# A change to a kernel

A Trainium2 kernel in raw Bass. Each change is traced through the code before it is run; then its result is given, and at the end why.

## The inputs

From the reference program:

~~~python
D_MODEL = 1024
BATCH = 1
SEQ = 1024
DEPTH = 2
NORM_EPS = 1e-6
D_FF = 4 * D_MODEL
QBLK = 128
NEG_INF = -1e30
FORCE_SCORE = 1e4
NUM_BUCKETS = 32
MAX_DISTANCE = 1024
LRU_WIDTH = D_MODEL // 2
LRU_BLOCKS = 8
LRU_BLOCK_DIM = LRU_WIDTH // LRU_BLOCKS
CONV_WIDTH = 4
LRU_C = 8.0
MLA_HEADS = 8
MLA_NOPE = 64
MLA_ROPE = 32
MLA_QK = MLA_NOPE + MLA_ROPE
MLA_V = 64
MLA_Q_RANK = 384
MLA_KV_RANK = 256
ROPE_THETA = 10000.0
HY_SPLITS = (LRU_WIDTH, LRU_WIDTH, MLA_Q_RANK, MLA_KV_RANK, MLA_ROPE)
HY_IN = sum(HY_SPLITS)
HY_OUT = LRU_WIDTH + MLA_HEADS * MLA_V
NSA_HEADS = 16
NSA_GROUPS = 2
NSA_HPG = NSA_HEADS // NSA_GROUPS
NSA_DK = 64
NSA_DV = 64
NSA_KV = NSA_GROUPS * NSA_DK
CMP_BLOCK = 32
CMP_STRIDE = 16
CMP_HIDDEN = 256
SLC_BLOCK = 64
SLC_TOPN = 8
WINDOW = 512
NSA_SPLITS = (NSA_HEADS * NSA_DK,) + (NSA_KV,) * 6 + (3 * NSA_HEADS,)
NSA_IN = sum(NSA_SPLITS)
NSA_OUT = NSA_HEADS * NSA_DV
N_EVEN = (DEPTH + 1) // 2
N_ODD = DEPTH // 2
~~~

The reference program's inputs, by name, type and shape:

~~~text
x: float32 [1, 1024, 1024]
rel_bias: float32 [32, 16]
norm_mix: float32 [2, 1024]
norm_mlp: float32 [2, 1024]
mlp_w1: float32 [2, 1024, 4096]
mlp_w2: float32 [2, 4096, 1024]
hy_w_in: float32 [1, 1024, 1696]
lru_conv_w: float32 [1, 4, 512]
lru_conv_b: float32 [1, 512]
lru_wa: float32 [1, 8, 64, 64]
lru_ba: float32 [1, 8, 64]
lru_wx: float32 [1, 8, 64, 64]
lru_bx: float32 [1, 8, 64]
lru_lambda: float32 [1, 512]
mla_q_norm: float32 [1, 384]
mla_kv_norm: float32 [1, 256]
mla_w_uq: float32 [1, 384, 768]
mla_w_ukv: float32 [1, 256, 1024]
mla_qn_q: float32 [1, 96]
mla_qn_k: float32 [1, 96]
hy_w_out: float32 [1, 1024, 1024]
nsa_w_in: float32 [1, 1024, 1840]
nsa_cmp_pos_k: float32 [1, 32, 64]
nsa_cmp_w1_k: float32 [1, 2048, 256]
nsa_cmp_w2_k: float32 [1, 256, 64]
nsa_cmp_pos_v: float32 [1, 32, 64]
nsa_cmp_w1_v: float32 [1, 2048, 256]
nsa_cmp_w2_v: float32 [1, 256, 64]
nsa_q_norm: float32 [1, 64]
nsa_k_norm: float32 [1, 3, 64]
nsa_w_out: float32 [1, 1024, 1024]
~~~

## The kernel

This version passes the check below. Parts that the changes do not touch are left out, as marked.

~~~python
from contextlib import ExitStack
import concourse.bass as bass
from concourse import mybir
F32 = mybir.dt.float32
F32R = mybir.dt.float32r
ALU = mybir.AluOpType
ACT = mybir.ActivationFunctionType
AX = mybir.AxisListType.X
P = 128
S = 1024
D = 1024
NT = S // P
KC = D // P
HALF = 512
# ... lines 15 to 50 left out
N_UP = 14
N_DOWN = 14
N_W = N_UP + N_DOWN
# ... lines 54 to 64 left out
def build_program(nc, xT, pieces, cst, sel, prm, gatew, relx, onehot, w1c, w2c, blkind, out):
    ctx = ExitStack()
    with ctx:
        base = (nc.sbuf_base + 63) // 64 * 64
        A0, A_W = 0, 14848
        B0 = A0 + A_W
        W0 = B0 + 16384
        G0 = W0 + 16384
        C0 = G0 + 4096
        def at(name, word, shape, dt=F32):
            return nc.alloc_sbuf_tensor_at(name, shape, dt, offset=base + 4 * word)
# ... lines 76 to 79 left out
        ps = ctx.enter_context(nc.psum_tensor("ps", [P, 8, HALF], F32))
# ... lines 81 to 111 left out
        hid_hi = [at("hid_hi0", A0 + 8192, [P, 4, HALF], F32R), at("hid_hi1", G0, [P, 4, HALF], F32R)]
        hid_lo = [at("hid_lo0", A0 + 10240, [P, 4, HALF], F32R), at("hid_lo1", G0 + 2048, [P, 4, HALF], F32R)]
        xsq = at("xsq", G0, [P, 2, S])
        xacc = at("xacc", G0 + 2048, [P, S])
        xrs = at("xrs", A0 + 10240, [P, S])
        xdiag = at("xdiag", A0 + 8192, [P, NT, P])
        NA, ND, NU, NQ = ([at("%s%d" % (n, k), o, [P] + shape) for k, o in enumerate((o1, o2))]
                          for n, o1, o2, shape in (("nah", G0, A0 + 13312, [HALF]), ("ndh", G0 + 512, A0 + 13824, [4, P]),
                                                   ("nuh", G0 + 1024, A0 + 8192, [2, HALF]),
                                                   ("nqh", G0 + 2048, A0 + 12288, [2, HALF])))
        U_hi = at("U_hi", B0, [P, KC, S], F32R)
        U_lo = at("U_lo", B0 + 8192, [P, KC, S], F32R)
        W_hi = at("W_hi", W0, [P, 4, PIECE], F32R)
        W_lo = at("W_lo", W0 + 8192, [P, 4, PIECE], F32R)
        W_hi0 = at("W_hi0", B0 + 14336, [P, PIECE], F32R)
        U_lo2 = at("U_lo2", A0 + 8192, [P, 2, S], F32R)
        W_raw = at("W_raw", W0 + 8192, [P, 4, PIECE])
        RING = [A0 + 8192 + 1024 * i for i in range(4)] + [G0 + 1024 * i for i in range(3)]
        RH = [at("RH%d" % i, o, [P, HALF], F32R) for i, o in enumerate(RING)]
        RL = [at("RL%d" % i, o + HALF, [P, HALF], F32R) for i, o in enumerate(RING)]
        RT = [at("RT%d" % i, o + HALF, [P, HALF]) for i, o in enumerate(RING)]
        RAW = [at("RAW%d" % k, o, [P, 4, HALF]) for k, o in enumerate((A0 + 12288, W0 + 6144))]
# ... lines 134 to 144 stand in the diff
        RHC = at("RHC", W0 + 13824, [P, HALF])
        U_raw = at("U_raw", B0 + 8192, [P, KC, S])
        U_rawh = at("U_rawh", B0, [P, KC, S])
        oh = at("oh", A0 + 11264, [33, ES_N + EW_N + 1120])
        esb = at("esb", A0 + 5120, [NH, ES_N + EW_N + 1120])
        rel = at("rel", A0 + 14336, [33, NH])
        lr = at("lr", A0, [P, LC, S])
        xg = at("xg", A0 + 4096, [P, LC, S])
        krope = at("krope", A0 + 8192, [32, S])
        kvlat = at("kvlat", A0 + 9216, [P, KVC, S])
        qlat = at("qlat", A0 + 11264, [P, QRC, S])
        gw = at("gw", A0 + 9216, [P, 2, LC, P])
        LX, LA, LI = ([at("%s%d" % (n, k), o + 1024 * j, [P, S]) for k, o in enumerate((G0, A0 + 4096))]
                      for j, n in enumerate(("xc", "lra", "lri")))
        lsq = at("lsq", G0 + 3072, [P, 2, HALF])
        lacc = at("lacc", A0 + 7168, [P, S])
        kr = at("kr", A0 + 14336, [P, NT, ROPE])
        krt = at("krt", A0 + 14592, [P, NT, ROPE])
        Q = at("Q", A0 + 4096, [P, NT, MH, MQK])
        K = at("K", B0, [P, NT, MH, MQK])
        V = at("V", B0 + 6144, [P, NT, MH * MV])
        kvl_hi = at("kvl_hi", G0, [P, KVC, S], F32R)
        kvl_lo = at("kvl_lo", G0 + 2048, [P, KVC, S], F32R)
# ... lines 168 to 173 left out
        MX = [at("MX%d" % k, o, [P, S]) for k, o in enumerate([G0 + 1024 * k for k in range(4)] + [W0 + 1024 * k for k in range(3)])]
        MT = [at("MT%d" % k, o, [P, S]) for k, o in enumerate((W0 + 3072, W0 + 9216, W0 + 10240, W0 + 11264))]
# ... lines 176 to 180 left out
        T4 = at("T4", G0, [P, 4, S])
        SQR = at("SQR", A0 + 14336, [P, 2, 2 * P])
        SQQ = at("SQQ", G0, [P, 2, HALF])
        W1C = [at("W1C%d" % k, W0 + 4096 + 8192 * (k % 2) + 2048 * (k // 2), [P, 8, CMP_HID]) for k in range(4)]
        TP = at("TP", A0 + 12288, [P, NG, 16, NCMP])
        HCT = at("HCT", G0 + 2048, [P, 4, 2, NCMP])
        W2C = at("W2C", G0 + 2560, [P, 2, 2, DK])
        CTMP = at("CTMP", G0 + 2816, [NCMP, NG, DK])
        GT = at("GT", G0 + 3072, [GATES, S])
# ... lines 190 to 194 left out
        MT16 = [at("MT16_%d" % k, o, [NSEL, S]) for k, o in enumerate((A0 + 13056, W0 + 12288))]
# ... lines 196 to 206 left out
        PT = [at("PT%d" % k, o, [P, S]) for k, o in enumerate((G0 + 3072, A0 + 12288, A0 + 13312, B0 + 14848))]
        PX = [at("PX%d" % k, o, [P, S]) for k, o in enumerate([W0 + 1024 * k for k in range(4)] + [G0 + 1024 * k for k in range(3)])]
        PTC = [at("PTC%d" % k, o, [NCMP, S]) for k, o in enumerate((W0 + 12288, G0 + 2048))]
# ... lines 210 to 214 left out
        STQ = at("STQ", G0, [P, 2, NT, 2, DK])
        PC = [at("PC%d" % k, o, [P, NT, NCMP]) for k, o in enumerate([W0 + 12288 + 2432 + 504 * k for k in range(3)]
                                                                     + [B0 + 14848, B0 + 14848 + 504])]
        PACC = at("PACC", G0 + 3072, [P, NG, NT, NCMP])
# ... lines 219 to 223 left out
        hm_d = dram("hm_d", [P, KC, S])
        hid_d = dram("hid_d", [N_UP, P, 7, HALF])
# ... lines 226 to 235 left out
        X_PARTS = ((0, 1), (1, 2), (2, 4), (4, 6), (6, 8))
        x_in = [sem("x_in%d" % k) for k in range(len(X_PARTS))]
# ... lines 238 to 247 left out
        sp_dve, sp_act = sem("softplus_dve"), sem("softplus_act")
# ... lines 249 to 252 left out
        m_rope, m_krope, m_up, m_upev = sem("krope_T"), sem("krope_in_K"), sem("up_ready"), sem("up_evac")
# ... lines 254 to 260 left out
        up_ready, up_free, sq_ok, hh, hl, dn_ready, dn_free = (
            sem("mlp_" + x) for x in "up_ready up_free sq hid_hi hid_lo down_ready down_free".split())
        class Again:
            def __init__(self, sem, base):
                self.sem, self.base = sem, base
            def at(self, n):
                return self.sem, self.base + n
        s_raw = Again(l_cv, 12)
        s_shi = Again(l_conv, 4)
        s_slo = Again(l_gate, 8)
        u_add = Again(l_sig, 8)
        u_hi = Again(l_tanh, 4)
        u_lod = Again(l_exp, 4)
        u_lop = Again(l_ix, 4)
        f_up = Again(l_aa, 4)
        f_copy = Again(l_t2, 4)
        f_hid = Again(l_mult, 4)
        f_relu = Again(l_b, 8)
        sq21 = Again(l_scan, 4)
        f_dn = Again(l_done, 4)
        f_ev = Again(m_g, 5)
        f_res = Again(m_hi, 5)
        q_hi = Again(m_lo, 5)
# ... lines 284 to 289 stand in the diff
        f_out = [Again(cst_in, 16), Again(ones_ok, 1)]
        q_in = [Again(b_ready, 7), Again(b_evac, 7)]
        out_done = sem("out_done")
        w_in, t4_in, ki_in = sem("cmp_w_in"), sem("cmp_T4_in"), sem("block_rows_in")
        c_tp, c_mm, c_gelu, c_out, c_sm, c_sd, c_gate = (
            sem("cmp_" + x) for x in "TP mm gelu out small sd gate".split())
        gd_in = sem("gains_in")
        k_sc, k_tr, k_hi, k_lo, k_cp, k_zero = (sem("nsa_k_" + x) for x in "scaled tr hi lo copied zero".split())
        q_zero = sem("q_rows_zero")
        cb_in = sem("cb_in")
        t_st, t_tr, t_hi, t_lo = (sem("q_" + x) for x in "staged T hi lo".split())
        t_sv = [sem("q_saved0"), sem("q_saved1")]
        e_qk, e_add, e_max, e_sub, e_exp, e_norm, e_acc, e_gated, e_tp, e_tpev, e_pv, e_o = (
            sem("c_" + x) for x in "qk add max sub exp norm acc gated tp tpev pv o".split())
        i_tp, i_tpev, i_mm, i_dve, i_mtr, i_mtrev, i_sv = (
            sem("imp_" + x) for x in "tp tpev mm dve mtr mtrev saved".split())
        a_in = [sem("head_q_in0"), sem("head_q_in1")]
        r_in = [sem("head_bias_in0"), sem("head_bias_in1")]
        x_qk, x_max, x_exp, x_ri, x_nm, x_t, x_cpa, x_cpv, x_pv, x_ev = (
            sem("attn_" + x) for x in "qk max exp rinv gated T copy_act copy_dve pv out".split())
        block = ctx.enter_context(nc.Block())
        MLP_UNITS = 2
        T0, T1 = slice(0, HALF), slice(HALF, S)
        U_SIDE = (((U_hi[:, 0:4, T0]), (U_lo[:, 0:4, T0])), (SH[0], SL[0]), (SH[1], SL[1]),
                  (U_hi[:, 4:8, T0], U_lo[:, 4:8, T0]), (SH[2], SL[2]), (U_hi[:, 0:4, T1], U_lo[:, 0:4, T1]),
                  (U_hi[:, 4:8, T1], U_lo[:, 4:8, T1]))
        def sub_tile(b, i):
            if b == 2:
                c, t = ((0, T1), (1, T1), (2, T1), (3, T1), (6, T0), (7, T0), (4, T1))[i]
                return U_hi[:, c, t], U_lo[:, c, t]
            if i in (0, 1, 6):
                c = (2 * i if i < 2 else 4) + b
                return U_hi[:, c, T0], U_lo[:, c, T0]
            k, c = (i - 2) // 2, (i - 2) % 2 * 2 + b
# ... lines 324 to 337 stand in the diff
            if q == 2:
                return f_up.at(7 * (14 * L + 14))
# ... lines 340 to 346 stand in the diff
        def unit_ready(L, n, i):
# ... lines 348 to 354 stand in the diff
            return RAW[n % 2][:, q, :].rearrange("p (k c) -> p k c", k=2)
        def ring(t, n):
            return t[:].rearrange("p (k c) -> p k c", k=4 if n < N_UP else 2)
        def units_in(L, n):
            return 16 * (14 * L + n // 2 + 1) + 16 * sum(m >= N_UP and m % 2 == n % 2 for m in range(n + 1)) + 16 * 7 * L
        def dram_piece(p):
            return p if p < P_IN1 else p - 4 + MLP_PIECES
        U_BANKS = ((4, 5, 6), (0, 1, 2))
        PROD_BANK = (0, 2, 0, 1, 0, 2, 0)
        D_BANKS = ((2, 3), (0, 1))
        def down_bank(d, i):
            return (D_BANKS[d % 2], (4, 5), (6, 7))[PROD_BANK[i]]
        EV = ((1, 2), (3, 4), (5, 6), (7, 7), (8, 9), (10, 10), (11, 11))
        def index(k, half):
            return 2 * k - 1 + half
        def out_bank(n):
            return n % 8 if n % 8 < 4 else 4 + n % 2
        def bank_user(n):
            return max(m for m in range(-1, n) if m < 0 or out_bank(m) == out_bank(n))
        Z1_BANKS = (0, 1, 2, 4, 5, 6, 7)
        def word(i):
# ... lines 376 to 399 left out
        M_NO = {x: n for n, x in enumerate(M_SEQ)}
# ... lines 401 to 445 left out
        def mlp_pe(pe, first_units, mm3, piece_read, pieces_read_now, sum_squares, spread, p0, layer):
            n0 = MLP_UNITS * layer
# ... lines 448 to 451 left out
            def up(n, s):
                for m in range(4):
                    if s == 0 and m % 2 == 0:
                        pe.wait_ge(ready, n * 2 + (p0 + 1 + m // 2))
                    pe.wait_ge(up_free, (n + n0) * 4 + m + 1)
# ... lines 457 to 460 left out
                    last.then_inc(up_ready, 1)
                    if s == 1 and m % 2 == 1:
                        piece_read()
            def down(n, s):
                pe.wait_ge(hl, (n + n0) * 4 + 6)
                for dc in range(KC):
# ... lines 467 to 477 left out
                    if n == MLP_UNITS - 1 and layer == 0 and dc == 0:
                        sum_squares(2, 0)
                    if n == MLP_UNITS - 1 and layer == 0 and dc == 2:
                        spread(2, 0)
            def fast_up(u):
                gu = N_UP * layer + u
                for i in range(7):
# ... lines 485 to 488 left out
                    if u == 1 and i == 0:
                        pe.wait_ge(up_free, 8 * layer + 12)
                    if i == 0 and u >= 2:
                        pe.wait_ge(*f_relu.at(gu - 1))
                    elif i == 1 and u >= 2:
                        pe.wait_ge(*f_hid.at(10 * (gu - 2) + 5))
                    elif i == 2:
                        pe.wait_ge(*f_copy.at(3 * gu + 1))
                    elif i == 3 and u >= 2:
                        pe.wait_ge(*f_hid.at(10 * (gu - 2) + 1))
                    elif i == 4:
                        pe.wait_ge(*f_copy.at(3 * gu + 3))
                    elif i == 6:
# ... lines 502 to 506 left out
                    last.then_inc(f_up.sem, 1)
            def fast_down(d):
                gd, n = N_DOWN * layer + d, N_UP + d
                for i in range(7):
                    pe.wait_ge(*unit_ready(layer, n, i))
                    if d % 2 == 0:
                        pe.wait_ge(*q_lo.at(sub_no(layer, d + 1, i)))
# ... lines 514 to 519 left out
                    elif i == 1 and d:
                        pe.wait_ge(*f_ev.at(11 * (gd - 1) + 10))
                    elif i == 3 and d:
# ... lines 523 to 527 left out
                            w = slice(k * 256 + m * P, k * 256 + (m + 1) * P)
                            a_hi, a_lo = sub_tile((d // 2 * 2 + k) % 3, i)
                            last = mm3(ps[:, down_bank(d, i)[m], :], RH[i][:, w], RL[i][:, w], a_hi, a_lo,
                                       k == 0 and i in (0, 1, 3), k == 1, i not in (0, 1, 3))
                        last.then_inc(f_dn.sem, 1)
            def up_bank(m):
                def operands(kc):
                    return (ps[:, m, :], *up_weights(m, kc), U_hi[:, kc, 0:HALF], U_lo[:, kc, 0:HALF])
                return operands
            pe.wait_ge(ready, p0 + 2)
            pe.wait_ge(up_free, 4 * n0 + 4)
            first_units([up_bank(m) for m in range(4)], up_ready, n_lo, KC * index(k, 0),
                        {1: lambda: sum_squares(k, 1), 3: lambda: spread(k, 1)})
            pe.wait_ge(n_lo, KC * (index(k, 1) + 1))
            up(1, 1)
            for u in range(N_UP):
                fast_up(u)
            for d in range(N_DOWN):
                fast_down(d)
            pe.wait_ge(*f_ev.at(11 * N_DOWN * (layer + 1)))
            down(0, 0)
            down(1, 1)
# ... lines 550 to 561 stand in the diff
                    act.wait_ge(used, P_MLP0 + 1 + (P_MLP1 - P_MLP0) * L)
                if j == 3:
                    act.wait_ge(up_ready, (1 + MLP_UNITS * L) * 4 + 4)
                src = (H[:, 4:8, T1], H[:, 0:4, T0], H[:, 0:4, T1], H[:, 4:8, T0])[j]
                A(SH[j][:] if j < 3 else U_hi[:, 0:4, T1], src, ACT.Copy).then_inc(s_shi.sem, 1)
            def unit_high(n, i):
                w = N_W * L + n
                if i == 0:
                    act.wait_ge(*u_in[n % 2].at(units_in(L, n)))
                if i in (1, 2, 4, 6):
                    act.wait_ge(*u_add.at(4 * w + (1, 3, 2, 4)[(1, 2, 4, 6).index(i)]))
                act.wait_ge(*ring_free(L, n, i))
                src = ring(RT[i], n) if i in (1, 2) else quarter(n, (B11, None, None, B21, B12, B22, B11)[i])
                A(ring(RH[i], n), src, ACT.Copy).then_inc(u_hi.sem, 1)
            def put_aside(u, j):
                gu = N_UP * L + u
                act.wait_ge(*f_up.at(7 * gu + j + 1))
                if u:
                    act.wait_ge(*f_hid.at(10 * (gu - 1) + (1, 3, 5)[j]))
                A((CX, CW, CY)[j][:], ps[:, U_BANKS[u % 2][(0, 2, 0)[j]], :], ACT.Copy).then_inc(f_copy.sem, 1)
            def hidden_last(u):
                gu = N_UP * L + u
                act.wait_ge(*f_up.at(7 * gu + 7))
                if u:
                    act.wait_ge(*f_hid.at(10 * (gu - 1) + 8))
                A(H21[:], ps[:, U_BANKS[u % 2][0], :], ACT.Relu).then_inc(f_relu.sem, 1)
                act.wait_ge(*f_relu.at(gu + 1))
                A(H21[:], H21[:], ACT.Square).then_inc(sq21.sem, 1)
            def sub_high(q, i):
                if q == 0:
                    act.wait_ge(*f_hid.at(10 * (14 * L + 11) + 10))
                elif q == 1:
                    act.wait_ge(*f_hid.at(10 * (14 * L + 12) + 10))
                else:
# ... lines 596 to 625 stand in the diff
                    unit_high(N_UP + d + 1, i)
                    if d + 2 < N_DOWN:
                        sub_high(d + 2, i)
            for j in range(2):
                act.wait_ge(*p_in.at(64 * (L + 1)))
                A(U_hi[:, 4 * j:4 * j + 4, T1], U_raw[:, 4 * j:4 * j + 4, T1], ACT.Copy).then_inc(split_hi, 1)
            for s in range(2):
                act.wait_ge(*f_dn.at(14 * (14 * L + 13) + (8, 14)[s]))
                for m in range(4):
                    A(hid_hi[s][:, m, :], PHR[s][:, m, :], ACT.Copy).then_inc(hh, 1)
        def mlp_dve(dve, sum_first, norm_steps, layer):
            V_ = nc.vector
            n0 = MLP_UNITS * layer
            L = layer
            def comb_sum(j):
                A11, A12, A21, A22 = H[:, 0:4, T0], H[:, 4:8, T0], H[:, 0:4, T1], H[:, 4:8, T1]
                o, x, y, op = ((A22, A21, A22, ALU.add), (A21, A11, A21, ALU.subtract), (A11, A22, A11, ALU.subtract),
                               (A12, A12, A11, ALU.subtract))[j]
                dve.wait_ge(n_lo, KC * (index(2 * L + 1, 1) + 1))
                if j:
                    dve.wait_ge(*s_raw.at(4 * L + j))
                V_.tensor_tensor(o, x, y, op).then_inc(s_raw.sem, 1)
            def comb_low(j):
                dve.wait_ge(*s_shi.at(4 * L + j + 1))
                src = (H[:, 4:8, T1], H[:, 0:4, T0], H[:, 0:4, T1], H[:, 4:8, T0])[j]
                hi, lo = (SH[j][:], SL[j][:]) if j < 3 else (U_hi[:, 0:4, T1], U_lo[:, 0:4, T1])
                V_.tensor_tensor(lo, src, hi.bitcast(F32), ALU.subtract).then_inc(s_slo.sem, 1)
            def unit_low(n, i):
                w = N_W * L + n
                dve.wait_ge(*u_hi.at(7 * w + i + 1))
                if i == 2:
                    dve.wait_ge(*u_add.at(4 * w + 4))
                src = ring(RT[i], n) if i in (1, 2) else quarter(n, (B11, None, None, B21, B12)[i])
                V_.tensor_tensor(ring(RL[i], n), src, ring(RH[i], n).bitcast(F32),
# ... lines 660 to 678 stand in the diff
                V_.tensor_tensor(t[4], t[0], H21[:], ALU.subtract).then_inc(f_hid.sem, 1)
                dve.wait_ge(*f_hid.at(10 * gu + 7))
                V_.tensor_tensor(t[2], t[1], t[0], ALU.subtract).then_inc(f_hid.sem, 1)
                dve.wait_ge(*f_hid.at(10 * gu + 9))
                V_.tensor_tensor(t[5], t[3], t[2], ALU.subtract).then_inc(f_hid.sem, 1)
            def sub_low(q, i):
                dve.wait_ge(*q_hi.at(sub_no(L, q, i)))
                hi, lo = sub_tile(q % 3, i)
                V_.tensor_tensor(lo, sub_raw(q, i), hi.bitcast(F32), ALU.subtract).then_inc(q_lo.sem, 1)
            def collect(d, i):
                gd = N_DOWN * L + d
                c0, c1 = (4 if i in (1, 2, 4, 5) else 0) + 2 * (d % 2), T1 if i in (1, 4, 6) else T0
                b = down_bank(d, i)
                first = d == 0 and i in (0, 1, 2, 6)
                if i in (0, 1, 2, 4):
                    for m in range(2):
                        o = H[:, c0 + m, c1]
                        dve.wait_ge(*f_dn.at(14 * gd + 2 * i + m + 1))
                        if i == 4:
                            dve.wait_ge(*f_ev.at(11 * gd + EV[1][m]))
                        elif d >= 2:
                            dve.wait_ge(*f_ev.at(11 * (gd - 2) + EV[(3, 4, 5)[i]][m]))
                        if first:
                            V_.tensor_copy(o, ps[:, b[m], :]).then_inc(f_ev.sem, 1)
                        else:
                            V_.tensor_tensor(o, o, ps[:, b[m], :], ALU.add).then_inc(f_ev.sem, 1)
                    return
                o = H[:, c0:c0 + 2, c1]
                dve.wait_ge(*f_dn.at(14 * gd + 2 * i + 2))
                if i < 6:
                    dve.wait_ge(*f_ev.at(11 * gd + (2 if i == 3 else 6)))
                elif d >= 2:
                    dve.wait_ge(*f_ev.at(11 * (gd - 2) + 11))
                if first:
                    V_.tensor_copy(o, ps[:, b[0]:b[0] + 2, :]).then_inc(f_ev.sem, 1)
                else:
# ... lines 715 to 721 stand in the diff
                dve.wait_ge(hh, 8 * L + 4 * s + m + 1)
                V_.tensor_tensor(hid_lo[s][:, m, :], PHR[s][:, m, :], hid_hi[s][:, m, :].bitcast(F32), ALU.subtract
                                 ).then_inc(hl, 1)
            comb_sum(0)
            comb_sum(1)
            comb_sum(2)
# ... lines 728 to 767 stand in the diff
                    if 1 <= i <= 5 and d + 1 < N_DOWN:
                        unit_low(N_UP + d + 1, i - 1)
                    if i and d + 2 < N_DOWN:
                        sub_low(d + 2, i - 1)
                    if i == 3 and d in (1, 3, 5, 7):
                        add_residual(d // 2)
                    if d == N_DOWN - 1 and i in (4, 5):
                        hidden(0, 2 * (i - 4))
                        hidden(0, 2 * (i - 4) + 1)
                if d + 2 < N_DOWN:
                    sub_low(d + 2, 6)
            for m in range(4):
                hidden(1, m)
            def add_one(n, s, dc):
                cols = slice(s * HALF, (s + 1) * HALF)
                dve.wait_ge(dn_ready, (n + n0) * 8 + dc + 2)
                dve.wait_ge(dn_free, (n + n0) * 8 + dc + 4)
                V_.tensor_tensor(H[:, dc, cols], H[:, dc, cols], ps[:, 4 + dc % 4, :], ALU.add
                                 ).then_inc(dn_free, 1)
            def add(n, s, sum_first=None):
                for dc in range(KC):
# ... lines 789 to 792 left out
            add(MLP_UNITS - 2, 0, None if layer else sum_first)
            if layer:
                add(MLP_UNITS - 1, 1)
            else:
                norm_steps(2, G_MIX1, lambda dc: add_one(MLP_UNITS - 1, 1, dc))
        def mlp_pool(pool, split_one, layer):
# ... lines 799 to 815 left out
            def unit_low(n, i):
                w = N_W * L + n
                pool.wait_ge(*u_hi.at(7 * w + i + 1))
                G_.tensor_tensor(ring(RL[i], n), quarter(n, (B22, B11)[i - 5]), ring(RH[i], n).bitcast(F32), ALU.subtract
                                 ).then_inc(u_lop.sem, 1)
            for n in range(N_W):
                unit_sums(n)
                for i in range(5, 7):
                    unit_low(n, i)
# ... lines 825 to 829 left out
        def mlp_sp(sp, load, layer):
            L = layer
            p0 = (P_MLP0, P_MLP1)[L]
            dma = nc.sync.dma_start
            def spill(half, c):
                cols = (T0, T1)[half]
                sp.wait_ge(o_added, 16 * L + 8 * half + c + 1)
                dma(hm_d[:, c, cols], H[:, c, cols]).then_inc(s_spill.sem, 16)
            def load_plain(j):
                sp.wait_ge(used, p0 + j - 3)
                dma(W_raw[:, (p0 + j) % 4, :], pieces[M_PIECE[L] + 2 * j]).then_inc(loaded[(p0 + j) % 4], 16)
            def load_unit(n):
                if n >= 2:
                    sp.wait_ge(*u_lod.at(5 * (N_W * L + n - 1)))
                    sp.wait_ge(*u_lop.at(2 * (N_W * L + n - 1)))
                if n < N_UP:
                    dma(RAW8[n % 2][:], pieces[M_PIECE[L] + 4 + 2 * n].rearrange("p (k c) -> p k c", k=KC)).then_inc(u_in[n % 2].sem, 16)
                    return
                d = n - N_UP
                for k in range(2):
                    src = pieces[M_PIECE[L] + 5 + 2 * SUB_ORDER[d // 2 * 2 + k]].rearrange("p (q j c) -> p q j c", q=4, j=2)
                    dma(RAW[n % 2][:, :, k * 256:(k + 1) * 256], src[:, :, d % 2, :]).then_inc(u_in[n % 2].sem, 16)
            def store_plain(s, m):
                sp.wait_ge(sq_ok, (s + MLP_UNITS * L) * 4 + m + 1)
# ... lines 854 to 867 stand in the diff
                else:
                    dma(RHC[:], src[:, 0, :]).then_inc(q_in[1].sem, 16)
                    dma(U_rawh[:, 5:8, T1], src[:, 1:4, :]).then_inc(q_in[1].sem, 16)
                    dma(U_raw[:, 5:8, T1], src[:, 4:7, :]).then_inc(q_in[1].sem, 16)
# ... lines 872 to 878 stand in the diff
            spill(1, 0)
            spill(1, 1)
            load_plain(0)
            spill(1, 2)
            spill(1, 3)
            load_plain(1)
            for c in range(4, KC):
                spill(1, c)
            sp.wait_ge(x_lo, KC + L * KC)
            load_unit(0)
            for m in range(4):
                store_plain(0, m)
            sp.wait_ge(*p_out.at(128 * L + 64))
            for m in range(4):
                store_plain(1, m)
            sp.wait_ge(used, p0 + 2)
            load_unit(1)
            for u in range(N_UP):
                load_unit(u + 2)
# ... lines 898 to 907 stand in the diff
            load_residual(0)
            load_residual(1)
            for d in range(N_DOWN):
                if d and N_UP + d + 2 < N_W:
                    load_unit(N_UP + d + 2)
                if d == 3:
                    load_residual(2)
                if d == 5:
                    load_residual(3)
                if d + 4 < N_DOWN:
                    load_sub(d + 4)
            sp.wait_ge(*q_lo.at(98 * (L + 1)))
            sp.wait_ge(*f_dn.at(14 * (14 * L + 12)))
            for j in range(2):
                dma(U_raw[:, 4 * j:4 * j + 4, T1], pieces[M_PIECE[L] + 1 + 2 * j].rearrange("p (c n) -> p c n", c=4)).then_inc(p_in.sem, 16)
            sp.wait_ge(*p_out.at(128 * (L + 1)))
            for s in range(2):
                dma(PHR[s][:], hp_d[s]).then_inc(p_in.sem, 16)
        SP_COUNT = 27
        Z0 = 28
        ZE = 28
# ... lines 929 to 940 left out
        def _(sp):
# ... lines 942 to 947 left out
            for p, piece in enumerate((0, 1, 4, 5, 6, 2, 3, 7, 8, 9, 10, 11)):
                if p >= 4:
                    sp.wait_ge(used, p - 3)
                if p == 1:
                    for k in (2, 3, 4):
                        c0, c1 = X_PARTS[k]
                        if k < 4:
                            sp.wait_ge(x_in[k - 2], 16)
                        nc.sync.dma_start(H[:, c0:c1, :], xT[:, c0:c1, :]).then_inc(x_in[k], 16)
# ... lines 957 to 962 left out
                    for k in (2, 4):
                        sp.wait_ge(x_in[k], 16)
# ... lines 965 to 1247 left out
        def _(pe):
# ... lines 1249 to 1339 left out
            def z0_chunk(c):
# ... lines 1341 to 1344 left out
                for half, b, ks in project_cols(0, p, c % 2, lambda h: (2 * c + h) % 4, m_):
                    pe.wait_ge(*z0_freed(2 * c + half - 4))
                    for kc, (wh, wl, uh, ul) in enumerate(ks):
# ... lines 1348 to 1398 left out
            for t in range(NT):
                for j in range(2):
# ... lines 1401 to 1403 left out
                    elif n >= 4:
                        pe.wait_ge(*z0_freed(20 + n))
                    elif n >= 2:
# ... lines 1407 to 1469 left out
            def m_weigh(s):
# ... lines 1471 to 1473 left out
                elif s % NT == 0:
# ... lines 1475 to 1547 left out
            pe.wait_ge(dn_free, 4 + 8 * MLP_UNITS - 3)
            first_units([z1_unit(t, P_IN1, t) for t in range(4)], z_ready, n_lo, KC * index(2, 0),
                        {2: lambda: sum_squares(2, 1), 7: lambda: spread(2, 1)})
            pe.wait_ge(dn_free, 4 + 8 * MLP_UNITS)
            first_units([z1_unit(t, P_IN1, t) for t in range(4, 7)], z_ready, n_lo, KC * index(2, 1))
            n = 7
            for p in (P_IN1, P_IN1 + 2, P_KC1, P_KV1, P_GATE1):
                pair = p not in (P_KC1, P_GATE1)
                pe.wait_ge(ready, p + 1 + pair)
                if p == P_KC1:
                    for c in range(2):
                        for half, b, ks in project_cols(0, p, c, lambda h: Z1_BANKS[(n + h) % 7]):
                            pe.wait_ge(z_evac, n + half - 6 + ZE)
                            for kc, (wh, wl, uh, ul) in enumerate(ks):
# ... lines 1562 to 1564 left out
                elif p == P_GATE1:
                    for half, b, ks in project_cols(0, p, 0, lambda h: Z1_BANKS[(n + h) % 7], GATES):
                        pe.wait_ge(z_evac, n + half - 6 + ZE)
                        for kc, (wh, wl, uh, ul) in enumerate(ks):
# ... lines 1569 to 1758 left out
            def weigh_p(s):
# ... lines 1760 to 1764 left out
                elif s == 0:
# ... lines 1766 to 1788 left out
        def _(act):
            A = nc.scalar.activation
            act.sem_inc(up_free, 4)
            act.dma_start(pr[:], prm[:, :]).then_inc(const_in, 16)
            for k in range(2):
                c0, c1 = X_PARTS[k]
                act.dma_start(H[:, c0:c1, :], xT[:, c0:c1, :]).then_inc(x_in[k], 16)
            def square(k, half, c):
                q = index(k, half)
                if k == 2:
                    act.wait_ge(dn_free, 4 + 8 * (MLP_UNITS - 2 + half) + c + 1)
                    act.wait_ge(hl, 4 * MLP_UNITS + 2)
# ... lines 1801 to 1804 left out
                elif half:
                    act.wait_ge(n_acc, 7 * q)
                A(NQ[k == 2][:, c % 2, :], H[:, c, half * HALF:(half + 1) * HALF], ACT.Square).then_inc(n_sq, 1)
# ... lines 1808 to 1816 left out
            def norm(k):
# ... lines 1818 to 1822 left out
                if k == 2:
                    act.wait_ge(dn_free, 4 + 8 * MLP_UNITS)
# ... lines 1825 to 1827 left out
            A(sm[:, 4:8], sm[:, 0:4], ACT.Exp, scale=-1.0).then_inc(sp_act, 1)
            for c in range(KC):
                for k in range(len(X_PARTS)):
                    if X_PARTS[k][0] == c:
                        act.wait_ge(x_in[k], 16)
# ... lines 1833 to 1835 left out
                A(xsq[:, c % 2, :], H[:, c, :], ACT.Square).then_inc(n_sq, 1)
# ... lines 1837 to 1857 left out
            def z0_out(c):
                for half in range(2):
# ... lines 1860 to 1863 left out
                    if c < 9:
# ... lines 1865 to 1868 left out
                        elif c == 7:
                            act.wait_ge(m_ssq, 1)
                        elif c == 8:
                            act.wait_ge(m_acc, half + 3)
                        act.wait_ge(z_evac, n - 7)
                        A(lacc[:, cols] if c in (4, 7) else lsq[:, half, :], z, ACT.Square).then_inc(m_sq, 1)
                    elif c == 9:
# ... lines 1876 to 1939 left out
            for t in range(NT):
# ... lines 1941 to 1944 left out
                A(hsq[:, t % 2, :], bank(b), ACT.Square, scale=rsd[:, 8 + t:9 + t]).then_inc(h_sq, 1)
# ... lines 1946 to 1950 left out
            def query_square(j, t):
                n = 2 * NT + NT * j + t
                act.wait_ge(h_red, n - NT - 1)
                if j == 0:
                    A(hsq[:, t % 2, 0:384], ps[:, (n + 4) % 8, 0:384], ACT.Square, scale=rsd[:, t:t + 1]).then_inc(h_sq, 1)
                else:
                    act.wait_ge(m_upev, n + 1)
                    A(hsq[:, t % 2, 0:384].rearrange("p (h d) -> p h d", h=4), Q[:, t, 4:8, :], ACT.Square).then_inc(h_sq, 1)
# ... lines 1959 to 2046 left out
            for p in (P_IN1, P_IN1 + 2, P_KC1, P_KV1, P_GATE1):
                for t in range(4 if p == P_KC1 else 2 if p == P_GATE1 else NT):
                    act.wait_ge(z_ready, n + 1 + Z0)
                    b = Z1_BANKS[n % 7]
                    if p < P_KC1:
                        if n >= 2:
                            act.wait_ge(h_red, n - 1 + HD0)
                        A(SQQ[:, n % 2, :], bank(b), ACT.Square).then_inc(h_sq, 1)
                        c0 = (p - P_IN1) * COLS
                        A(ZQ[:, t, c0:c0 + HALF], bank(b), ACT.Copy).then_inc(z_evac, 1)
                    elif p == P_KC1:
                        A(KCV[:, t // 2, t % 2 * HALF:(t % 2 + 1) * HALF], ps[:, b, :], ACT.Copy).then_inc(z_evac, 1)
                    elif p == P_KV1:
                        first = (0, 1) if word(p) < word(p + 1) else (1, 0)
                        act.wait_ge(h_red, n - 4 - 1 + HD0)
                        A(SQR[:, t % 2, :].rearrange("p (j n) -> p j n", j=2), bank(b).rearrange("p (j n) -> p j n", j=2)[:, :, 0:P],
                          ACT.Square).then_inc(h_sq, 1)
# ... lines 2064 to 2179 left out
            act.dma_start(H[:, 4:8, :], h_d[:, 4:8, :]).then_inc(x_in[0], 16)
            norm(3)
            mlp_act(act, 1)
            for half in range(2):
                for dc in range(KC):
                    act.wait_ge(dn_free, 4 + 8 * (2 * MLP_UNITS - 2 + half) + dc + 1)
# ... lines 2186 to 2189 left out
        def _(dve):
# ... lines 2191 to 2221 left out
            def scaled(k, half, g0, c):
# ... lines 2223 to 2227 left out
                elif k != 2:
# ... lines 2229 to 2278 left out
            def softplus(part):
# ... lines 2280 to 2284 left out
                if part == 0:
                    dve.wait_ge(sp_act, 1)
# ... lines 2287 to 2304 left out
            for c in range(KC):
# ... lines 2306 to 2313 left out
                elif c:
# ... lines 2315 to 2449 left out
            def q_finish(k, part):
# ... lines 2451 to 2465 left out
                elif part == 1:
# ... lines 2467 to 2470 left out
                elif part == 2:
# ... lines 2472 to 2474 left out
                elif part == 3:
# ... lines 2476 to 2539 left out
            for s in range(M_STEP):
# ... lines 2541 to 2558 left out
                elif s < 9:
# ... lines 2560 to 2564 left out
                for c in {M_STEP - 3: K_ORDER[0:1], M_STEP - 2: K_ORDER[1:2], M_STEP - 1: K_ORDER[2:4]}.get(s, ()):
# ... lines 2566 to 2570 left out
            def add_out(k, n):
# ... lines 2572 to 2575 left out
                elif c < 4:
                    dve.wait_ge(h_in, 48)
                else:
                    dve.wait_ge(x_in[0], 32)
# ... lines 2580 to 2780 left out
def layouts(inp):
# ... lines 2782 to 2869 left out
    for j, x in enumerate((a["nsa_cmp_pos_k"][0], a["nsa_cmp_pos_v"][0])):
        prm[:, G_POS + 16 * j:G_POS + 16 * (j + 1)] = x.reshape(16, 2 * DK).T
    gatew = np.zeros((P, 2, LC, P), f)
    for j, x in enumerate((a["lru_wa"][0], a["lru_wx"][0])):
# ... lines 2874 to 2894 left out
~~~

## The check

Each version is built for the chip and then run in the instruction-level simulator with its race detector on. The run must end, and the outputs must be finite and agree with the reference within bounds. A version can fail by a data race, a semaphore race, a deadlock, NaN or inf, wrong values, a read of memory that it has not written, or a refusal by the build. The simulator fills memory that was never written with NaN and refuses most reads of bytes that still belong to an earlier tile. The race detector takes semaphore waits and drains, with what follows from them, as order. Queue order serves between TensorE's matmuls and transposes, except in the row-tile case below; on another engine it does not order a compute instruction's write after an earlier compute instruction's read, whatever the distance. It also counts as data races, when nothing orders them, two engines on one PSUM bank and 32-partition quadrant, reads included; two matmuls from different row tiles of one tiling mode into one bank and quadrant; and two Pool instructions in which different Q7 cores both read or both write the same 16 partitions, the cores being counted from each operand's start partition. A wait on an engine's compute instruction covers its earlier compute instructions. Most reads of SBUF or PSUM bytes last written under another tensor's name are refused, padding included.

## Change 1, to the kernel above

~~~diff
--- before.py
+++ after.py
@@ -134,11 +134,13 @@
         RAW8 = [at("RAW8_%d" % k, o, [P, KC, COLS]) for k, o in enumerate((A0 + 12288, W0 + 6144))]
         SH = [at("SH%d" % k, W0 + 2048 * k, [P, 4, HALF], F32R) for k in range(3)]
         SL = [at("SL%d" % k, W0 + 8192 + 2048 * k, [P, 4, HALF], F32R) for k in range(3)]
-        HO = [at("HO%d" % k, A0 + 3584 * k, [P, 7, HALF]) for k in range(2)]
+        HOA = [at("HOA%d" % k, A0 + 2048 * k, [P, 4, HALF]) for k in range(2)]
+        HOB = [at("HOB%d" % k, A0 + 4096 + 2048 * k, [P, 3, HALF]) for k in range(2)]
+        HO = [[HOA[k][:, i, :] if i < 4 else HOB[k][:, i - 4, :] for i in range(7)] for k in range(2)]
         CX, CW, CY, H21 = [at(n, W0 + 14336 + 512 * k, [P, HALF]) for k, n in enumerate(("CX", "CW", "CY", "H21"))]
         RES = [at("RES%d" % k, W0 + 14336 + 1024 * k, [P, S]) for k in range(2)]
         PH = [[at("PH%d_%d" % (h, m), o, [P, HALF]) for m, o in enumerate(x)]
-              for h, x in enumerate(([A0 + 8192 + 1024 * m for m in range(4)], [G0 + 1024 * m for m in range(4)]))]
+              for h, x in enumerate(([A0 + 8192 + 1024 * m for m in range(4)], [G0 + 3072, G0 + 3584, A0 + 14336, G0 + 2048]))]
         PHR = [at("PHR%d" % h, o, [P, 4, HALF]) for h, o in enumerate((W0 + 4096, W0 + 12288))]
         RHA = at("RHA", W0 + 4096, [P, 4, HALF])
         RHB = at("RHB", W0 + 12288, [P, 3, HALF])
@@ -284,6 +286,7 @@
         q_lo = Again(m_rs, 1)
         s_spill = Again(x_in[1], 16)
         f_back = Again(x_in[2], 16)
+        r_back = Again(sp_act, 1)
         p_out = Again(x_in[3], 16)
         p_in = Again(x_in[4], 16)
         u_in = [Again(oh_in, 32), Again(gw_in, 16)]
@@ -324,14 +327,14 @@
             return SH[k][:, c, :], SL[k][:, c, :]
         def sub_raw(q, i):
             if q < 2:
-                return HO[1 - q][:, i, :]
+                return HO[1 - q][i]
             if q % 2 == 0:
                 return RHA[:, i, :] if i < 4 else RHB[:, i - 4, :]
             if i == 0:
                 return RHC[:]
             return (U_rawh, U_raw)[(i - 1) // 3][:, 5 + (i - 1) % 3, T1]
         def sub_no(L, q, i):
-            return 98 * L + (2 * i + q + 1 if q < 2 else 7 * q + i + 1)
+            return 98 * L + 7 * q + i + 1
         def sub_free(L, q, i):
             if q < 2:
                 return f_up.at(7 * (14 * L + 13) + (1, 1, 2, 2, 3, 3, 4)[i])
@@ -340,7 +343,7 @@
             return f_dn.at(14 * (14 * L + 2 * ((q - 3) // 2) + 1) + 2 * i + 2)
         def ring_free(L, n, i):
             if n == 0:
-                return p_out.at(128 * L + 64 * (i // 4 + 1))
+                return p_out.at(128 * L + 64 * (i // 6 + 1))
             if n <= N_UP:
                 return f_up.at(7 * (14 * L + n - 1) + i + 1)
             return f_dn.at(14 * (14 * L + n - 15) + 2 * i + 2)
@@ -348,7 +351,7 @@
             w = N_W * L + n
             return u_lod.at(5 * w + i + 1) if i < 5 else u_lop.at(2 * w + i - 4)
         def stored(L, u):
-            return f_out[u % 2].at(16 * (6 * L + (5 if u == 13 else u // 2) + 1))
+            return f_out[u % 2].at(32 * (6 * L + (5 if u == 13 else u // 2) + 1))
         def quarter(n, q):
             if n < N_UP:
                 return RAW8[n % 2][:, q // 2 * 4:q // 2 * 4 + 4, q % 2 * P:(q % 2 + 1) * P]
@@ -550,12 +553,15 @@
         def mlp_act(act, layer):
             A = nc.scalar.activation
             L = layer
+            def plain_relu(s, m):
+                act.wait_ge(up_ready, (s + MLP_UNITS * L) * 4 + m + 1)
+                A(PH[s][m][:], ps[:, m, :], ACT.Relu).then_inc(up_free, 1)
+            def plain_square(s, m):
+                act.wait_ge(up_free, (s + MLP_UNITS * L) * 4 + m + 5)
+                A(PH[s][m][:], PH[s][m][:], ACT.Square).then_inc(sq_ok, 1)
             def plain_hidden(s, m):
-                c = (s + MLP_UNITS * L) * 4 + m
-                act.wait_ge(up_ready, c + 1)
-                A(PH[s][m][:], ps[:, m, :], ACT.Relu).then_inc(up_free, 1)
-                act.wait_ge(up_free, c + 5)
-                A(PH[s][m][:], PH[s][m][:], ACT.Square).then_inc(sq_ok, 1)
+                plain_relu(s, m)
+                plain_square(s, m)
             def comb_high(j):
                 act.wait_ge(*s_raw.at(4 * L + (1, 3, 2, 4)[j]))
                 if j == 2:
@@ -596,30 +602,38 @@
                     act.wait_ge(*q_in[q % 2].at(16 * (2 + q % 2) * (6 * L + q // 2)))
                 act.wait_ge(*sub_free(L, q, i))
                 A(sub_tile(q % 3, i)[0], sub_raw(q, i), ACT.Copy).then_inc(q_hi.sem, 1)
+            for m in range(4):
+                plain_relu(0, m)
+            for m in range(4):
+                plain_square(0, m)
             comb_high(0)
             comb_high(1)
-            for m in range(4):
-                plain_hidden(0, m)
+            unit_high(0, 0)
             plain_hidden(1, 0)
-            for i in range(4):
-                unit_high(0, i)
+            unit_high(0, 1)
+            unit_high(0, 2)
             plain_hidden(1, 1)
             comb_high(2)
+            for i in range(3, 6):
+                unit_high(0, i)
             plain_hidden(1, 2)
             plain_hidden(1, 3)
             comb_high(3)
-            for i in range(4, 7):
-                unit_high(0, i)
+            unit_high(0, 6)
             for u in range(N_UP):
                 for i in range(7):
                     if i < 3:
                         put_aside(u, i)
                     if i == 6:
                         hidden_last(u)
+                    if u == N_UP - 1 and i < 3:
+                        sub_high(0, 2 * i)
+                        sub_high(0, 2 * i + 1)
                     unit_high(u + 1, i)
-                    if u == N_UP - 1:
-                        for x in {0: (0, 1), 1: (2, 3), 2: (4, 5), 3: (6,)}.get(i, ()):
-                            sub_high(0, x)
+                    if u == N_UP - 1 and i >= 3:
+                        if i == 3:
+                            sub_high(0, 6)
+                        for x in ((0, 1), (2, 3), (4, 5), (6,))[i - 3]:
                             sub_high(1, x)
             for d in range(N_DOWN - 1):
                 for i in range(7):
@@ -660,19 +674,19 @@
                                  ALU.subtract).then_inc(u_lod.sem, 1)
             def hidden_out(u, j):
                 gu = N_UP * L + u
-                o = HO[u % 2][:, (0, 6, 3)[j], :]
+                o = HO[u % 2][(0, 6, 3)[j]]
                 dve.wait_ge(*f_up.at(7 * gu + (4, 5, 6)[j]))
                 dve.wait_ge(*f_copy.at(3 * gu + (1, 2, 3)[j]))
                 if j == 0 and 2 <= u and u != 13:
                     dve.wait_ge(*stored(L, u - 2))
-                elif j == 0 and u == 13:
-                    dve.wait_ge(*q_lo.at(98 * L + 14))
+                elif j < 2 and u == 13:
+                    dve.wait_ge(*q_lo.at(98 * L + 6 + j))
                 V_.tensor_tensor(o, ps[:, U_BANKS[u % 2][(1, 0, 2)[j]], :], (CX, CW, CY)[j][:], ALU.add).then_inc(f_hid.sem, 1)
                 dve.wait_ge(*f_hid.at(10 * gu + 2 * j + 1))
                 V_.scalar_tensor_tensor(o, o, 0.0, o, ALU.max, ALU.mult).then_inc(f_hid.sem, 1)
             def hidden_sums(u):
                 gu = N_UP * L + u
-                t = [HO[u % 2][:, i, :] for i in range(7)]
+                t = HO[u % 2]
                 dve.wait_ge(*sq21.at(gu + 1))
                 dve.wait_ge(*f_hid.at(10 * gu + 6))
                 V_.tensor_tensor(t[1], H21[:], t[6], ALU.add).then_inc(f_hid.sem, 1)
@@ -715,7 +729,7 @@
                     V_.tensor_tensor(o, o, ps[:, b[0]:b[0] + 2, :], ALU.add).then_inc(f_ev.sem, 1)
             def add_residual(j):
                 c = (0, 1, 4, 5)[j]
-                dve.wait_ge(*f_back.at(96 * L + (64 if j < 2 else 96)))
+                dve.wait_ge(*r_back.at(64 * L + 32 * (j // 2 + 1)))
                 dve.wait_ge(*f_ev.at(11 * (14 * L + 2 * j + 1)))
                 V_.tensor_tensor(H[:, c, :], H[:, c, :], RES[j % 2][:], ALU.add).then_inc(f_res.sem, 1)
             def hidden(s, m):
@@ -728,40 +742,43 @@
             comb_low(0)
             comb_sum(3)
             comb_low(1)
-            for i in range(5):
+            for i in range(3):
                 unit_low(0, i)
             comb_low(2)
+            unit_low(0, 3)
+            unit_low(0, 4)
             comb_low(3)
             for u in range(N_UP):
                 unit_low(u + 1, 0)
                 if u:
                     hidden_sums(u - 1)
+                for i in range(3):
+                    if i:
+                        unit_low(u + 1, i)
+                    if u == N_UP - 1:
+                        sub_low(0, 2 * i)
+                        sub_low(0, 2 * i + 1)
+                hidden_out(u, 0)
                 if u == N_UP - 1:
-                    for i in range(2):
-                        sub_low(0, i)
-                        sub_low(1, i)
-                unit_low(u + 1, 1)
+                    sub_low(0, 6)
+                unit_low(u + 1, 3)
                 if u == N_UP - 1:
-                    for i in range(2, 4):
-                        sub_low(0, i)
-                        sub_low(1, i)
-                unit_low(u + 1, 2)
-                if u == N_UP - 1:
-                    for i in range(4, 7):
-                        sub_low(0, i)
-                        sub_low(1, i)
-                hidden_out(u, 0)
-                unit_low(u + 1, 3)
+                    sub_low(1, 0)
+                    sub_low(1, 1)
                 hidden_out(u, 1)
                 unit_low(u + 1, 4)
+                if u == N_UP - 1:
+                    sub_low(1, 2)
+                    sub_low(1, 3)
                 hidden_out(u, 2)
+            for i in range(4, 7):
+                sub_low(1, i)
+            hidden_sums(N_UP - 1)
+            dve.wait_ge(*q_lo.at(98 * L + 14))
             for d in range(N_DOWN):
                 for i in range(7):
-                    if d == 0 and i == 1:
-                        hidden_sums(N_UP - 1)
-                        dve.wait_ge(*stored(L, 13))
                     if d == 1 and i == 0:
-                        dve.wait_ge(*f_back.at(96 * L + 64))
+                        dve.wait_ge(*f_back.at(32 * (L + 1)))
                     if d in (2, 4, 6, 8) and i == 0:
                         dve.wait_ge(*f_res.at(4 * L + d // 2))
                     collect(d, i)
@@ -854,14 +871,15 @@
                 dma(hp_d[s, :, m, :], PH[s][m][:]).then_inc(p_out.sem, 16)
             def store_hidden(u):
                 sp.wait_ge(*f_hid.at(10 * (14 * L + u) + 10))
-                dma(hid_d[u], HO[u % 2][:]).then_inc(f_out[u % 2].sem, 16)
+                dma(hid_d[u][:, 0:4, :], HOA[u % 2][:]).then_inc(f_out[u % 2].sem, 16)
+                dma(hid_d[u][:, 4:7, :], HOB[u % 2][:]).then_inc(f_out[u % 2].sem, 16)
             def load_sub(q):
                 src = hid_d[SUB_ORDER[q]]
                 sp.wait_ge(*stored(L, SUB_ORDER[q]))
                 if q >= 4:
                     sp.wait_ge(*q_lo.at(sub_no(L, q - 2, 6)))
                 else:
-                    sp.wait_ge(*f_up.at(7 * (14 * L + 14)))
+                    sp.wait_ge(*f_up.at(7 * (14 * L + 13) + (5 if q == 2 else 7)))
                 if q % 2 == 0:
                     dma(RHA[:], src[:, 0:4, :]).then_inc(q_in[0].sem, 16)
                     dma(RHB[:], src[:, 4:7, :]).then_inc(q_in[0].sem, 16)
@@ -872,7 +890,7 @@
             def load_residual(j):
                 if j >= 2:
                     sp.wait_ge(*f_res.at(4 * L + j - 1))
-                dma(RES[j % 2][:], hm_d[:, (0, 1, 4, 5)[j], :]).then_inc(f_back.sem, 16)
+                dma(RES[j % 2][:], hm_d[:, (0, 1, 4, 5)[j], :]).then_inc(r_back.sem, 16)
             for c in range(KC):
                 spill(0, c)
             sp.wait_ge(*s_spill.at(128 * (2 * L + 1)))
@@ -898,10 +916,9 @@
                 if u and u - 1 < 11:
                     store_hidden(u - 1)
             load_sub(2)
+            load_unit(N_UP + 2)
+            store_hidden(13)
             load_sub(3)
-            store_hidden(13)
-            load_unit(N_UP + 2)
-            sp.wait_ge(*q_lo.at(sub_no(L, 1, 6)))
             sp.wait_ge(*stored(L, 13))
             for c in (2, 6):
                 dma(H[:, c:c + 2, :], hm_d[:, c:c + 2, :]).then_inc(f_back.sem, 16)
~~~

### Trace

1. Hunks in order.
 - HO becomes HOA (4 slices) plus HOB (3 slices). PH[1] moves to G0+3072, G0+3584, A0+14336, G0+2048.
 - New `r_back` on `sp_act`.
 - `sub_raw` indexes the lists. `sub_no` is now q-major.
 - `ring_free` for n=0 uses `i // 6`. `stored` counts 32 per store.
 - ACT: plain relus and squares split, unit 0 and subs 0 and 1 reordered.
 - DVE: guards of `hidden_out`, `add_residual` on `r_back`, new order, `hidden_sums(13)` and a `q_lo` wait before the down loop, `f_back` threshold.
 - SP: two DMAs per hidden store, earlier `load_sub`, reordered tail with one `q_lo` wait removed, residuals on `r_back`.

2. Words of HO. HOA0 is A0..2048, HOA1 2048..4096, HOB0 4096..5632, HOB1 6144..7680. H itself is declared in lines left out. Its 8192 words fit A0..8192, with RING and PH[0] starting just above, so chunk c would be A0+1024c. HO[0] then lies in chunks 0, 1, 4, 5 and HO[1] in 2, 3, 6, 7.

3. Does the first hidden write race with the reads of H? `hidden_out(0,1)` now writes slice 6, at A0+5120, chunk 5 T0, which `comb_low(3)` reads on DVE. Queue order does not help. In `hidden_out(0,0)` the second operation waits `f_hid` at 1, an increment of a DVE instruction after `comb_low(3)`. That wait covers the read, and `comb_low(3)` itself waited for ACT's `comb_high(3)`. Slice 0 stays at A0..512 and slice 3 at A0+1536, where they were. The sums into slices 1, 2, 4, 5 come later still.

4. PH[1] against the rings. Ring 4 is G0..1024, ring 5 G0+1024..2048, ring 6 G0+2048..3072. PH1_0 and PH1_1 fill G0+3072..4096, the end of G. PH1_2 fills A0+14336..14848, exactly the end of A_W. RAW0 and RAW8_0 end at 14336 if COLS is 256. Only PH1_3 meets a ring, ring 6, and `i // 6` gives 128 for i=6, which covers all eight plain stores. Rings 0-3 overlap PH[0] and wait for 64. Earlier holders such as kr, SQR and MX3 belong to mixers that finish before the norm; ACT writes PH[1] after `up_ready`, behind `n_lo`. Left-out names at A0+14336 cannot be checked.

5. Rings 4 and 5 are written earlier; do they meet the norm scratch NA, ND, NU at G0? `unit_high(0,4)` follows `plain_hidden(1,1)`, whose `up_ready` comes from PE after `n_lo` reached `KC * (index(k, 1) + 1)`. The norm is finished there, and DVE and Pool lows follow `u_hi`.

6. Plain hidden counts. `up_free` starts at 4; relus 0..3 bring 5..8, and squares wait for m+5 = 5..8. PE's `up(1,1)` waits for 5..8 too. Layer 1 begins at 12 = 4*n0+4. `sq_ok` remains in m order.

7. ACT start for a cycle. The four relus need only PE's first units. `unit_high(0,0)` needs `load_unit(0)` and p_out 64, which SP gives after four squares already issued. `comb_high(2)` sits before `unit_high(0,3)`; DVE runs lows 0-2, then `comb_low(2)`, then 3 and 4, then `comb_low(3)`. No ACT instruction there waits on a DVE low. `unit_high(0,6)` follows all plain squares, so 128 is reachable.

8. Sub numbering. ACT at u=13: (0,0),(0,1); (0,2),(0,3); (0,4),(0,5); at i=3 (0,6),(1,0),(1,1); then (1,2),(1,3); (1,4),(1,5); (1,6). DVE: 0..5, then 6 after `hidden_out(13,0)`, then (1,0),(1,1), (1,2),(1,3), (1,4..6). Both match 7q+i+1. PE waits `sub_no(layer, 1, i)` = 8+i, covering all of sub 0. q=2 begins at 15.

9. Overwrite of HO[1] by u=13. j=0 writes slice 0 after q_lo 6; j=1 writes slice 6 after q_lo 7, which covers every sub 0 read; slice 3 and the sums follow. ACT's reads precede through `q_hi`. HO[1] was last stored for u=9, and `hidden_out(11,0)` waited for that.

10. Cycle at u=13. `hidden_out(13,1)` needs DVE past (0,6), unit_low 3 and (1,0),(1,1). ACT issues those at i=3, needing at most f_up 4. Product 3 needs an old `f_hid`, and product 4 needs `put_aside(13,2)`, issued at i=2. `hidden_last(13)` needs f_up 7; PE's wait for i=6 is left out, but even an f_hid of this unit's j=1 is reachable. `sub_high(1,0)` needs hidden_sums(12), at the start of DVE's u=13.

11. Stores. Six per parity and layer: 0,2,..,10 and 1,..,9,13. `stored(L,13)` is 32*(6L+6), matching two DMAs of 16. The next store on a parity cannot issue before the previous 32 arrived, so no partial fill confuses a wait. The Trainium skill's DMA page warns about two transfers in flight sharing a semaphore; here each wait is for the sum of both.

12. Loads. q=2 writes W0+4096 and W0+12288 (SH2, SL2), last read by product 4, and f_up +5 covers it. q=3 writes the end of SL2 and T1 of U, after +7. `load_unit(16)` between them needs the lows of unit 14, which do not depend on later SP work.

13. Removed `q_lo` wait on SP. The reload of chunks 2, 3, 6, 7 touches HO[1] only. `stored(L,13)` implies that f_hid's final increment came, after sub 0 and after the CX, CW, CY, H21 reads, so the RES loads are safe as well. Sub 1 reads HO[0]; `collect(0, ·)` writes chunks 0, 1, 4, 5 after DVE's own `q_lo.at(98 * L + 14)`. The first four copies fill both halves of those chunks under H's name. d=1 waits f_back 32(L+1), two DMAs per layer.

14. `r_back`: sp_act holds 1 from softplus. Residuals 0 and 1 give 33, residuals 2 and 3 give 65, layer 1 adds 64. The waits 1+64L+32 and 1+64L+64 match. Residual 2 waits for f_res 1, residual 3 for f_res 2; `add_residual(2)` at d=5 needs both, and both producers ran at d=1 and d=3. The old wait for 1 is met long before any of these.

15. Weighing: no fault found in the printed lines. The riskiest access is HO[0] slice 6 on chunk 5 at u=0, closed by the `f_hid.at(10 * gu + 2 * j + 1)` wait. What remains open is an unseen holder of A0+14336 or G0+3584. The forecast is a pass.

Verdict before the run: it passes the check (chance of passing: 82 in 100).

### Result

The version passed the check. It also gave the right result on a Trainium2 chip.

## Why change 1 passed

A near version read memory that it had not written, or went out of bounds:

~~~text
RuntimeError: Attempt to read data for sbuf tensor HOA0_137 (id: 94) accessed memory that's potentially conflicting with
  - HO0_0_123 (line 75, 
~~~

From that version to this one:

~~~diff
--- before.py
+++ after.py
@@ -135,7 +135,7 @@
         SH = [at("SH%d" % k, W0 + 2048 * k, [P, 4, HALF], F32R) for k in range(3)]
         SL = [at("SL%d" % k, W0 + 8192 + 2048 * k, [P, 4, HALF], F32R) for k in range(3)]
-        HO = [[at("HO%d_%d" % (k, i), A0 + 2048 * k + HALF * (i if i < 4 else 4 + i), [P, HALF]) for i in range(7)] for k in range(2)]
         HOA = [at("HOA%d" % k, A0 + 2048 * k, [P, 4, HALF]) for k in range(2)]
         HOB = [at("HOB%d" % k, A0 + 4096 + 2048 * k, [P, 3, HALF]) for k in range(2)]
+        HO = [[HOA[k][:, i, :] if i < 4 else HOB[k][:, i - 4, :] for i in range(7)] for k in range(2)]
         CX, CW, CY, H21 = [at(n, W0 + 14336 + 512 * k, [P, HALF]) for k, n in enumerate(("CX", "CW", "CY", "H21"))]
         RES = [at("RES%d" % k, W0 + 14336 + 1024 * k, [P, S]) for k in range(2)]
@@ -287,5 +287,5 @@
         s_spill = Again(x_in[1], 16)
         f_back = Again(x_in[2], 16)
-        r_back = Again(x_in[0], 16)
+        r_back = Again(sp_act, 1)
         p_out = Again(x_in[3], 16)
         p_in = Again(x_in[4], 16)
@@ -328,5 +328,5 @@
         def sub_raw(q, i):
             if q < 2:
-                return HO[1 - q][i][:]
+                return HO[1 - q][i]
             if q % 2 == 0:
                 return RHA[:, i, :] if i < 4 else RHB[:, i - 4, :]
@@ -675,5 +675,5 @@
             def hidden_out(u, j):
                 gu = N_UP * L + u
-                o = HO[u % 2][(0, 6, 3)[j]][:]
+                o = HO[u % 2][(0, 6, 3)[j]]
                 dve.wait_ge(*f_up.at(7 * gu + (4, 5, 6)[j]))
                 dve.wait_ge(*f_copy.at(3 * gu + (1, 2, 3)[j]))
@@ -687,5 +687,5 @@
             def hidden_sums(u):
                 gu = N_UP * L + u
-                t = [HO[u % 2][i][:] for i in range(7)]
+                t = HO[u % 2]
                 dve.wait_ge(*sq21.at(gu + 1))
                 dve.wait_ge(*f_hid.at(10 * gu + 6))
~~~

The easiest place to break was the name under which the hidden bytes are written. `store_hidden` now reads whole tensors: `dma(hid_d[u][:, 0:4, :], HOA[u % 2][:])` and the same for `HOB`. The check's rule is that most reads of SBUF or PSUM bytes last written under another tensor's name are refused.

The near version allocated each slice as its own tensor, `at("HO%d_%d" % (k, i), ...)`. `hidden_out` and `hidden_sums` wrote through those names. Its message says a read of `HOA0` conflicts with `HO0_0`. The reader is most likely the DMA of an even unit; the message does not name the instruction.

Here `HO = [[HOA[k][:, i, :] if i < 4 else HOB[k][:, i - 4, :] ...]]` makes every slice a view. DVE's writes, the reads through `sub_raw` and the store all carry `HOA` or `HOB`. The addresses are the same in both versions, so only the name differs there.

The other difference is `r_back`, moved from `x_in[0]` to `sp_act`. DVE has `dve.wait_ge(x_in[0], 32)` for a reload of `H[:, 4:8, :]`. Starting at 16, the residual DMAs of layer 0 would have carried that count past 32 early. That is a likely second fault, not run, since the message came first. On `sp_act` the only other printed wait is for 1, during softplus.

The trace in hindsight. No step closed the risk that the near version met: the trace lists the views in step 1 and checks addresses in step 2, but never asks under which name `store_hidden` reads. It mentions a name only for H, in step 13. The ordering risks are closed well by steps 3, 4, 9 and 14. Step 14 counts `r_back` correctly at 33 and 65.

Step 13 is false in "The first four copies": the `first` branch runs in four `collect` calls (i = 0, 1, 2, 6) but issues seven copies, 2+2+2+1. Its conclusion that chunks 0, 1, 4, 5 are filled stands.

Steps 2, 4 and 10 rest partly on left-out lines: H's declaration, COLS and other holders of A0+14336, and PE's wait for i=6. The pass settles these for the simulator, and the chip gave the right result.

To carry over. When a buffer is split so that one instruction writes slices and a DMA reads the whole, check that the slices are views of the very tensor the DMA reads. When a semaphore is reused for a new DMA, check every later wait on it as well.
